# A change to a kernel

A Trainium2 kernel in raw Bass. Each change is traced through the code before it is run; then its result is given, and at the end why.

## The inputs

From the reference program:

~~~python
D_MODEL = 1024
BATCH = 1
SEQ = 1024
DEPTH = 1
DEC_BATCH = 8
DEC_SEQ = 4
PAST_LEN = 1024
PAGE_SIZE = 128
POOL_WIDTH = D_MODEL // 2
POOL_WINDOWS = (2, 4, 8, 16)
POOL_GROUP = POOL_WIDTH // len(POOL_WINDOWS)
POOL_HIST = max(POOL_WINDOWS) - 1
ATTN_WIDTH = D_MODEL - POOL_WIDTH
HEAD_DIM = 64
N_HEADS = ATTN_WIDTH // HEAD_DIM
IDX_HEADS = 4
IDX_DIM = 64
TOPK_MAX = 256
Q_BLOCK = 128
D_FF = 4 * D_MODEL
NORM_EPS = 1e-6
NEG_INF = -1e30
IN_SPLITS = (POOL_WIDTH, ATTN_WIDTH, ATTN_WIDTH, ATTN_WIDTH,
             IDX_HEADS * IDX_DIM, IDX_DIM, IDX_HEADS)
IN_WIDTH = sum(IN_SPLITS)
kernel_name = 'hymba_pool_dsa_hybrid_step'
_drawn_inputs = setup_inputs
def setup_inputs(seed: int = 0) -> dict:
    key = jax.random.key(seed)
    ks = jax.random.split(key, 20)
    n_pages = PAST_LEN // PAGE_SIZE
    n_used = DEC_BATCH * n_pages
    n_pool = (n_used * 5) // 4
    f32 = jnp.float32
    nrm = lambda k, s, sc=1.0: jax.random.normal(k, s, f32) * sc
    page_table = jax.random.permutation(ks[7], n_pool)[:n_used].reshape(DEC_BATCH, n_pages).astype(jnp.int32)
    return {
        'x_prompt': nrm(ks[0], (BATCH, SEQ, D_MODEL)),
        'x_sample': nrm(ks[1], (DEC_BATCH, DEC_SEQ, D_MODEL)),
        'cache_k': nrm(ks[2], (DEPTH, n_pool, PAGE_SIZE, N_HEADS, HEAD_DIM)),
        'cache_v': nrm(ks[3], (DEPTH, n_pool, PAGE_SIZE, N_HEADS, HEAD_DIM)),
        'cache_kidx': nrm(ks[4], (DEPTH, n_pool, PAGE_SIZE, IDX_DIM)),
        'state_pool': nrm(ks[5], (DEPTH, DEC_BATCH, POOL_HIST, POOL_WIDTH)),
        'page_table': page_table,
        'ln1': 1.0 + nrm(ks[8], (DEPTH, D_MODEL), 0.1),
        'w_in': nrm(ks[9], (DEPTH, D_MODEL, IN_WIDTH), D_MODEL ** -0.5),
        'w_pool': nrm(ks[10], (DEPTH, len(POOL_WINDOWS), POOL_GROUP, POOL_GROUP), POOL_GROUP ** -0.5),
        'pool_scale': 1.0 + nrm(ks[11], (DEPTH, POOL_WIDTH), 0.1),
        'w_out': nrm(ks[12], (DEPTH, D_MODEL, D_MODEL), D_MODEL ** -0.5),
        'ln2': 1.0 + nrm(ks[13], (DEPTH, D_MODEL), 0.1),
        'w_ff1': nrm(ks[14], (DEPTH, D_MODEL, D_FF), D_MODEL ** -0.5),
        'w_ff2': nrm(ks[15], (DEPTH, D_FF, D_MODEL), D_FF ** -0.5),
        'ln_f': 1.0 + nrm(ks[16], (D_MODEL,), 0.1),
    }
def setup_inputs(seed=0):
    import zlib
    import numpy as np
    out = dict(_drawn_inputs(seed))
    spreads = {}
    factors = {}
    for name, (base, spread) in spreads.items():
        noise = np.random.default_rng([zlib.crc32(name.encode()), seed]).standard_normal(out[name].shape)
        drawn = base * np.exp(spread * noise) if base else spread * noise
        out[name] = __import__('jax').numpy.asarray(drawn.astype(out[name].dtype))
    for name, factor in factors.items():
        out[name] = (out[name] * factor).astype(out[name].dtype)
    return out
~~~

## The kernel

This version passes the check below. Parts that the changes do not touch are left out, as marked.

~~~python
import concourse.bass as bass
from concourse import mybir
from contextlib import ExitStack
def hymba_pool_dsa_step(nc, x_prompt, x_sample, cache_k, cache_v, cache_kidx, state_pool, page_table,
                        ln1, w_in, w_pool, pool_scale, w_out, ln2, w_ff1, w_ff2, ln_f,
                        y_prompt, y_sample, k_prompt, v_prompt, kidx_prompt, pool_prompt,
                        k_sample, v_sample, kidx_sample, pool_sample):
    F = mybir.dt.float32
    R = mybir.dt.float32r
    I = mybir.dt.int32
    BF = mybir.dt.bfloat16
    U8 = mybir.dt.uint8
    ALU = mybir.AluOpType
    ACT = mybir.ActivationFunctionType
    P = 128
    NP, D = x_prompt.shape[1], x_prompt.shape[2]
    NB, TS = x_sample.shape[0], x_sample.shape[1]
    NS = NB * TS
    T = NP + NS
    KC = D // P
    H, DH = cache_k.shape[3], cache_k.shape[4]
    PAGE = cache_k.shape[2]
    NPG = page_table.shape[1]
    NPOOL = cache_k.shape[1]
    DI = cache_kidx.shape[3]
    AW = H * DH
    PW = state_pool.shape[3]
    HIST = state_pool.shape[2]
# ... lines 29 to 33 left out
    NT = NP // P + 1
    QB = NP // P
# ... lines 36 to 49 left out
    ND = NR - NA
    moff = [P * j * (j + 1) // 2 for j in range(QB + 1)]
    U0, Q0, K0, V0 = 0, PW, PW + AW, PW + 2 * AW
    QI0 = PW + 3 * AW
    KI0 = QI0 + IH * DI
    C4 = AW // P
    N_QI, N_KI, N_U, N_V, N_K, N_Q = 0, 2, 3, 3 + C4, 3 + 2 * C4, 3 + 3 * C4
    N_OUT = 3 + 4 * C4
    N_FF = N_OUT + KC
    FG = 4
    NG = DFF // (FG * P)
    in_cols = ([QI0, QI0 + P, KI0] + [U0 + P * c for c in range(C4)] + [V0 + P * c for c in range(C4)]
               + [K0 + P * c for c in range(C4)] + [Q0 + P * c for c in range(C4)])
    xp = x_prompt[0].rearrange("(t p) d -> t p d", p=P)
    xs_d = x_sample.rearrange("b t d -> (b t) d")
    win = w_in[0].rearrange("(k p) n -> p k n", p=P)
    wout = w_out[0].rearrange("(k p) n -> p k n", p=P)
    wf1 = w_ff1[0].rearrange("(k p) (g c n) -> g c p k n", p=P, c=FG, n=P)
    wf2 = w_ff2[0].rearrange("(g k p) (b n) -> g b p k n", k=FG, p=P, n=2 * P)
    ck = cache_k[0].rearrange("n t h d -> n t (h d)")
    cv = cache_v[0].rearrange("n t h d -> n t (h d)")
    cki = cache_kidx[0]
    kp_o = k_prompt[0, 0].rearrange("(t p) h d -> p t (h d)", p=P)
    vp_o = v_prompt[0, 0].rearrange("(t p) h d -> p t (h d)", p=P)
    kip_o = kidx_prompt[0, 0].rearrange("(t p) d -> p t d", p=P)
    ks_o = k_sample[0].rearrange("b t h d -> (b t) (h d)")
    vs_o = v_sample[0].rearrange("b t h d -> (b t) (h d)")
    kis_o = kidx_sample[0].rearrange("b t d -> (b t) d")
    yp_o = y_prompt[0].rearrange("(t p) d -> t p d", p=P)
    ys_o = y_sample.rearrange("b t d -> (b t) d")
    xp_p = x_prompt[0].rearrange("(t p) d -> p t d", p=P)
    ctx = ExitStack()
    with ctx:
        base = (nc.sbuf_base + 31) // 32 * 32
        def at(name, off, shape, dt):
            return nc.alloc_sbuf_tensor_at(name, shape, dt, offset=base + off, align_bytes=16)
        A_X = 0
        A_Q = A_X + 2 * KC * T * 4
        A_K = A_Q + C4 * T * 4
        A_V = A_K + C4 * T * 4
        A_M = A_V + NT * AW * 4
        A_T = A_M + (moff[QB] + T) * 4
        A_W = A_T + KC * T * 4
        A_S = A_W + 6 * KC * P * 4
        XN = KC * T * 4
        def reg(name, off, n, dt=F):
            return at(name, off, [P, n], dt)
        xn_hi = at("xn_hi", A_X, [P, KC, T], R)
        xn_lo = at("xn_lo", A_X + XN, [P, KC, T], R)
        cc_hi = at("cc_hi", A_X, [P, KC, T], R)
# ... lines 100 to 106 stand in the diff
        kidx_rows = at("kidx_rows", A_K, [P, NB, NPG, DI], F)
        vchunk = at("vchunk", A_K + 2 * T * 4, [P, 2, T], F)
        xrow = at("xrow", A_V, [P, NT, D], F)
        vrow = at("vrow", A_V, [P, NT, AW], F)
        srel = at("srel", A_V, [P, SK], F)
        zqi = at("zqi", A_V + SK * 4, [P, 2, IH, NB * (NS + TS)], F)
        A_KT = A_V + (SK + 2 * IH * NB * (NS + TS)) * 4
        kidxT = at("kidxT", A_KT, [P, 2, NPG // 2 * PAGE], F)
        qswap = at("qswap", A_KT + NPG * PAGE * 4, [P, IH // 2, NS], F)
        XB = NT * P * 4
        xblk = [at(f"xblk{i}", (A_Q + T * 4, A_V)[i // 2] + XB * (i % 2), [P, NT, P], F) for i in range(4)]
        sqacc = at("sqacc", A_V + 2 * XB, [P, NT * P], F)
        sqt = at("sqt", A_V + 3 * XB, [P, TG[0][1]], F)
        assert 3 * XB + TG[0][1] * 4 <= (NT - 1) * AW * 4 and T * 4 + 2 * XB <= C4 * T * 4
        score = at("score", A_M, [P, moff[QB] + T], F)
        SO = moff[QB]
        chunk = [at(f"chunk{c}", A_Q + c * (16 + T) * 4 if c < 2 else A_K + 2 * T * 4 - (4 - c) * (16 + T) * 4,
                    [P, 16 + T], F) for c in range(C4)]
        pwork = [at("pwork0", A_Q + 2 * (16 + T) * 4, [P, 16 + T], F)]
        pooled = at("pooled", A_T, [P, C4, T], F)
        hist = at("hist", A_T, [NB * HIST, PW], F)
        RT = P * first_ranked
        qst = at("qst", A_T, [P, 2, IH, NP - RT], R)
        kst = at("kst", A_T + 2 * IH * (NP - RT) * 4, [P, NP], R)
        kirow = at("kirow", A_T + (2 * IH * (NP - RT) + NP) * 4, [P, NT, DI + IH], F)
        klow = at("klow", A_Q + 3 * T * 4, [P, NP], R)
        A_R = A_T + C4 * T * 4
        krow = at("krow", A_R, [P, 2, NT, P], F)
        pwork.append(at("pwork1", A_R + 2 * NT * P * 4, [P, 16 + T], F))
        A_U = A_R + 2 * NT * P * 4 + (16 + T) * 4
        UT = 16 + NS
        utail = at("utail", A_U, [UT, PW], F)
        ew = at("ew", A_U + PW * 4, [P, 2, NB, HIST + TS], F)
        assert A_T + (2 * IH * (NP - RT) + NP + NT * (DI + IH)) * 4 <= A_U + PW * 4
        assert A_U + PW * 4 + 2 * NB * (HIST + TS) * 4 <= A_T + KC * T * 4
        sjunk = [at("sjunk0", A_Q + 3 * (16 + T) * 4, [P, SK], BF),
                 at("sjunk1", A_Q + 3 * (16 + T) * 4 + SK * 2, [P, P * (QB - 1)], BF)]
        assert A_Q + 3 * (16 + T) * 4 + SK * 2 + P * (QB - 1) * 2 <= A_K + 2 * T * 4 - 2 * (16 + T) * 4
        cum = at("cum", A_R + 2 * NT * P * 4, [P, SK], F)
        eq = at("eq", A_U, [P, SK], BF)
        prob = at("prob", A_T, [P, 4, NP], F)
        probT = at("probT", A_T + 4 * NP * 4, [P, 2, NP], F)
        PB = BG * AW * 4
        page = [at(f"page{i}", A_T + (KC * T * 4 - PB if i == 0 else PB * (i - 1)), [P, BG, AW], F) for i in range(PS)]
        assert 6 * NP * 4 <= KC * T * 4 - PB and (PS - 1) * PB + C4 * NS * 4 <= KC * T * 4 - PB
        sampT = at("sampT", A_T + (PS - 1) * PB, [P, C4, NS], F)
        w_att = at("w_att", A_T, [P, C4, D], F)
        smp_sb = at("smp_sb", A_T + C4 * D * 4, [P, D], F)
        assert (C4 + 1) * D * 4 <= (PS - 1) * PB
        pageT = at("pageT", A_V, [P, 2, BG, C4, PAGE], F)
        assert 2 * PB <= (NT - 1) * AW * 4
        zq = at("zq", A_M, [P, C4, NB, H, TS], F)
        sorow = at("sorow", A_M, [P, AW], F)
        sprob = at("sprob", A_M + C4 * NB * HQ * 4, [P, G, SK], F)
        sprobT = at("sprobT", A_M + (C4 * NB * HQ + G * SK) * 4, [P, G, NPG + 1, P], F)
# ... lines 162 to 167 left out
        yrow = at("yrow", A_V, [P, NT - 1, D], F)
        ysrow = at("ysrow", A_V + 4 * HS, [NS, D], F)
        assert (NT - 1) * D * 4 <= 2 * HS and D * 4 <= 3 * TG[0][1] * 4 and A_V + 4 * HS + 3 * TG[0][1] * 4 <= A_W
# ... lines 171 to 174 left out
        wl_hi = [at(f"wl_hi{i}", A_X + 2 * i * WB, [P, KC * P], R) for i in range(FG)]
        wl_lo = [at(f"wl_lo{i}", A_X + (2 * i + 1) * WB, [P, KC * P], R) for i in range(FG)]
        ygT = at("ygT", A_X + XN, [P, KC, T], F)
# ... lines 178 to 190 left out
        g1 = sm("g1", [P, KC])
        g2 = sm("g2", [P, KC])
        lnfc = sm("lnfc", [P, KC])
        pscale = sm("pscale", [P, C4])
        onorm = at("onorm", small[0], [P, 2, 2, P], F)
        hroot = at("hroot", small[0], [P, TG[0][1]], F)
        wpool = sm("wpool", [P, C4, P])
        pages = sm("pages", [1, NB * NPG], I)
# ... lines 199 to 242 left out
        take("hist", 6)
# ... lines 244 to 286 left out
            for hf in range(n_half(j)):
                take(("pT", i, hf), 4 + turns % 2)
                turns += 1
        for q in range(NU // 2):
            take(("o", q), 6 + q % 2)
        def on_act(i, hf):
            return hf == 0 and (n_half(heads[i][0]) == 2 or i % 2 == 0)
        for g in range(G):
            for p in range(NPG):
                for j in range(BG):
                    take(("kT", g, p, j), 3 + j)
            for i in range(3):
                take(("sqk", g, i), i)
        for g in range(G):
            for i in range(3):
                take(("spT", g, i), 3 + i)
            if g == 0:
                for k in range(3):
                    take(("proj", N_OUT, k), 3 * (N_OUT % 2) + k)
            take(("so", g), 7 - g)
            take(("soT", g), 7 - g)
        for n in range(N_OUT + 1, N_FF):
            plan_proj(n)
        for i in range(2):
            take(("smp", i), 6 + i)
        take(("R", 0), 6)
        take("smpT", 4)
        take(("R", 1), 7)
        take(("R", 2), 6)
        ff_base = list(uses)
        FPS = 6
        LB = 2 + FPS * (NG - 1)
        LT = 4
        last_tiles = [(g, i, m) for g in range(3) for i in range(FG) for m in range(2)]
        for b in range(6):
            uses[b] += LB
        for q in range(len(last_tiles)):
            uses[q % LT] += 1
        for g in range(2):
            take(("ssqy", g), 7)
            for t in range(*TT[g]):
                for i in range(2):
                    take(("yT", t, i), 4 + (2 * t + i) % 3)
        for name, b in (((6, 0), 4), ((7, 0), 5), ((8, 0), 6), ((6, 1), 0), ((7, 1), 1), ((8, 1), 2)):
            take(("yT",) + name, b)
        take(("ssqy", 2), 7)
        def sem(name):
            return ctx.enter_context(nc.semaphore(name))
# ... lines 335 to 340 stand in the diff
        s_rt = sem("root")
        s_rs = sem("rstd_steps")
        s_xsc = sem("rows_scaled")
        s_hi = sem("norm_high")
        s_w = [sem(f"weights_loaded{s}") for s in range(2)]
        s_whi, s_wlo = sem("weights_high"), sem("weights_low")
        s_kwz = sem("kiwi_padding")
        s_qhi, s_qlo, s_qst = sem("queries_high"), sem("queries_low"), sem("queries_doubled")
        s_kid, s_klo, s_kid_dma = sem("kidx_high"), sem("kidx_low"), sem("kidx_stacked")
        s_krow = [sem(f"krow_stored{s}") for s in range(2)]
        s_store = sem("stored")
        s_wq, s_ws = sem("head_weights"), sem("sample_weights")
        s_relu = sem("score_relu")
        s_diag = sem("scores_causal")
        s_mask01 = sem("plain_masks")
        s_kl = sem("kidx_loaded")
        s_qsw = sem("queries_swapped")
        s_zqi = sem("zqi_made")
        s_sm = sem("sample_masked")
        s_cst = sem("search_constants")
        s_bs = sem("search_steps")
        s_cand = sem("candidate_set")
        s_acnt = sem("scalar_counts")
        s_psc = sem("pool_scale_shared")
        s_iota = sem("iota_made")
        s_mask = sem("mask_ready")
        s_mrk, s_msum = sem("mask_ties_ranked"), sem("mask_summed")
        s_pad = sem("chunk_padding")
        s_hl = sem("hist_loaded")
        s_rc = sem("window_shares")
        s_ut = sem("u_rows")
        s_uw = sem("u_times_window")
        s_pw = sem("pool_steps")
        s_pooled = sem("pooled")
        s_pst = sem("pool_stored")
        s_phi = sem("pool_high")
        s_nm = sem("negated_max")
        s_exp = sem("exp_done")
        s_rd = sem("denominator")
        s_rb = sem("denominator_spread")
        s_pvu = sem("unit_values_done")
        s_osh = sem("attention_shares")
        s_ohi, s_olo = sem("attention_high"), sem("attention_low")
        s_pg = [sem(f"page_loaded{s}") for s in range(PS)]
        s_watt = sem("w_att_loaded")
        s_pv = sem("page_used")
        s_zq = sem("zq_made")
        s_rep = sem("rep_made")
        s_wqp = sem("head_weights_part")
        s_sx = sem("sample_max")
        s_sT = sem("sample_columns")
        s_xb = [sem(f"x_block{i}") for i in range(4)]
        s_one = sem("ones_made")
        s_sqd, s_sqa, s_sqs = sem("h_squares"), sem("h_squares_added"), sem("sample_squares")
        s_nh, s_nl = sem("h_high"), sem("h_low")
        s_hm, s_hr, s_hi2 = sem("h_mean"), sem("h_root"), sem("h_inverse_root")
        s_hv, s_hn = sem("h_inverse"), sem("h_newton")
        s_fs, s_fh, s_fl = sem("mlp_square"), sem("mlp_high"), sem("mlp_low")
        s_lf = sem("lnf_loaded")
        s_ypad = sem("y_padding")
        s_ysq, s_ysa, s_yg = sem("y_squares"), sem("y_squares_added"), sem("y_gained")
        s_yo = sem("y_out")
        def wait_full(eng, name):
            b, u = plan[name]
            eng.wait_ge(full[b], u + 1)
            return bank[b]
        def wait_evac(eng, name):
            b, u = plan[name]
            eng.wait_ge(free[b], u + 1)
        def begin(pe, name):
            b, u = plan[name]
            if u:
                pe.wait_ge(free[b], u)
            return bank[b]
        def fullof(name):
            return full[plan[name][0]]
        def freeof(name):
            return free[plan[name][0]]
        def w_load(sp, n):
            if n >= 2:
                sp.wait_ge(s_wlo, n - 1)
            dst = w_raw[n % 2][:, :].rearrange("p (k n) -> p k n", k=KC)
            if n < N_OUT:
                c0 = in_cols[n]
                w = min(P, w_in.shape[2] - c0)
                sp.dma_start(dst[:, :, 0:w], win[:, :, c0:c0 + w]).then_inc(s_w[n % 2], 16)
            else:
                c0 = P * (n - N_OUT)
                sp.dma_start(dst, wout[:, :, c0:c0 + P]).then_inc(s_w[n % 2], 16)
        ROUNDS = 31
        def rows_of(j):
            if j == QB:
                return score[0:NS, SO:SO + SK], NS, SK
            return score[:, moff[j]:moff[j + 1]], P, P * (j + 1)
        block = ctx.enter_context(nc.Block())
        @block.sync
        def _(sp):
# ... lines 438 to 446 stand in the diff
            for b in range(NB):
                if b == 2:
                    w_load(sp, 2)
                for p in range(NPG):
                    pages_in(kidx_rows[:, b, p, :], cki, b, p, s_kl)
            for n in range(3, N_OUT + 2):
                w_load(sp, n)
                if n == N_V + 3:
                    wait_evac(sp, "utail")
                    n0 = UT - NS - HIST
                    sp.dma_start(pool_prompt[0, 0], utail[n0:n0 + HIST, :]).then_inc(s_pst, 16)
                    for b in range(NB):
                        r = UT - NS + TS * b
                        sp.dma_start(pool_sample[0, b, HIST - TS:HIST, :], utail[r:r + TS, :]).then_inc(s_pst, 16)
                    sp.dma_start(pool_sample[0, :, 0:HIST - TS, :], state_pool[0, :, TS:HIST, :]).then_inc(s_pst, 16)
            def unit_load(i):
                src, g, p = (ck, cv)[i // (G * NPG)], i // NPG % G, i % NPG
                if i == 0:
                    sp.wait_ge(s_mask, NR)
                    sp.wait_ge(s_krow[0], 6 * 16)
                    sp.wait_ge(s_krow[1], 4 * 16)
                if i == 1:
                    sp.wait_ge(s_pvu, NU)
                if PS <= i < PS + G * NPG:
                    wait_full(sp, ("kT", (i - PS) // NPG, (i - PS) % NPG, BG - 1))
                elif i >= PS:
                    sp.wait_ge(s_pv, i - PS + 1 - G * NPG)
                for j in range(BG):
                    pages_in(page[i % PS][:, j, :], src, g * BG + j, p, s_pg[i % PS])
            def x_load(n):
                c = slice(P * n, P * n + P)
                i = n if n < 2 else 2 + n % 2
                sp.dma_start(xblk[i][:, 0:NT - 1, :], xp_p[:, :, c]).then_inc(s_xb[i], 16)
                sp.dma_start(xblk[i][0:NS, NT - 1, :], xs_d[:, c]).then_inc(s_xb[i], 16)
            for i in range(G * NPG):
                unit_load(i)
            sp.wait_ge(s_zq, 1 + 2 * C4)
            x_load(0)
            x_load(1)
            for i in range(G * NPG):
                if i % 3 == 0:
                    w_load(sp, N_OUT + 2 + i // 3)
                unit_load(G * NPG + i)
                if i == 3:
                    wait_full(sp, ("sqk", 1, 2))
                    x_load(2)
                    x_load(3)
                if i in (10, 13):
                    n = 4 + (i - 10) // 3
                    wait_full(sp, ("proj", N_OUT + n - 2, 2))
                    x_load(n)
            for n in (KC - 2, KC - 1):
                wait_full(sp, ("proj", N_OUT + n - 2, 2))
                x_load(n)
            sp.wait_ge(s_pv, G * NPG)
            sp.dma_start(w_att[:, :, :], wout[:, C4:KC, :]).then_inc(s_watt, 16)
            sp.dma_start(lnfc[:, :], ln_f.rearrange("(k p) -> p k", p=P), allow_slow_non_contiguous=True).then_inc(s_lf, 16)
            def up_load(s, i, n0, back):
                n = n0 + i
                sp.wait_ge(s_wlo, n - 1 + 8 * back)
                dst = w_raw[n % 2][:, :].rearrange("p (k n) -> p k n", k=KC)
                sp.dma_start(dst, wf1[s, i]).then_inc(s_w[n % 2], 16)
            def down_load(s, i, n0, back):
                n = n0 + i
                sp.wait_ge(s_wlo, n - 1 + 8 * back)
                dst = w_raw[n % 2][:, :].rearrange("p (k n) -> p k n", k=FG)
                sp.dma_start(dst, wf2[s, i]).then_inc(s_w[n % 2], 16)
            for i in range(FG):
                up_load(0, i, N_FF, 0)
            with sp.Fori(0, NG - 1) as r:
# ... lines 517 to 522 left out
            for t in range(NT):
                for i in range(2):
                    wait_evac(sp, ("yT", t, i))
                dst, src = (yp_o[t], yrow[:, t, :]) if t < NT - 1 else (ys_o, ysrow[:, :])
                sp.dma_start(dst, src).then_inc(s_yo, 16)
        @block.gpsimd
        def _(pool):
# ... lines 530 to 629 left out
            def pool_part(c, i):
                src, es = chunk[c][:, :], ext[:, c]
                cur, ecur = (src, es) if i == 0 else (pwork[(i - 1) % 2][:, :], ew[:, (i - 1) % 2])
                if i == 0:
                    if c == 0:
                        wait_evac(pool, "hist")
# ... lines 636 to 703 left out
            nc.gpsimd.memset(ones[:, :], 1.0).then_inc(s_one, 1)
            for n in range(N_OUT + 2, N_FF):
                proj_split(n)
            def ff_split(n, last_use):
                pool.wait_ge(s_w[n[0] % 2], n[1])
                pool.wait_ge(*last_use)
                nc.gpsimd.tensor_tensor(w_hi[n[0] % 2][:, :], w_raw[n[0] % 2][:, :], zero_w, ALU.add).then_inc(s_whi, 1)
                pool.wait_ge(s_whi, n[2])
                nc.gpsimd.tensor_tensor(w_lo[n[0] % 2][:, :], w_raw[n[0] % 2][:, :],
                                        w_hi[n[0] % 2][:, :].bitcast(F), ALU.subtract).then_inc(s_wlo, 1)
            def block_no(n, r):
                return n, 16 * (n // 2 + 1) + 64 * r, n + 1 + 8 * r
            def up_last(i, r, base_):
                b = 3 * (i % 2) + 2
                return full[b], ff_base[b] + base_ + i // 2 + 1 + FPS * r
            def down_last(i, r, base_):
                return full[5], ff_base[5] + base_ + i + 1 + FPS * r
            def proj_last(n):
                b, u = plan[("proj", n, 2)]
                return full[b], u + 1
            for i in range(FG):
                if i == 1:
                    pool.wait_ge(s_nl, 3 * KC)
                ff_split(block_no(N_FF + i, 0), proj_last(N_FF + i - 2) if i < 2 else up_last(i - 2, 0, 0))
            def step_split(n0, r, prev_down, base_):
                for i in range(FG):
                    if i < 2:
                        last = prev_down[i]
                    else:
                        last = up_last(i - 2, r, base_)
                    ff_split(block_no(n0 + i, r), last)
                for i in range(FG):
                    last = up_last(i + 2, r, base_) if i < 2 else down_last(i - 2, r, base_ + 2)
                    ff_split(block_no(n0 + FG + i, r), last)
            step_split(N_FF + FG, 0, [up_last(2, 0, 0), up_last(3, 0, 0)], 2)
            with pool.Fori(0, NG - 2) as r:
                step_split(N_FF + FG + 8, r, [down_last(2, r, 4), down_last(3, r, 4)], 2 + FPS)
            n0 = N_FF + FG + 8 * (NG - 1)
            pool.wait_ge(full[5], ff_base[5] + LB - 2)
            for i in range(FG):
                n = n0 + i
                pool.wait_ge(s_w[n % 2], 16 * (n // 2 + 1))
                nc.gpsimd.tensor_tensor(wl_hi[i][:, :], w_raw[n % 2][:, :], zero_w, ALU.add).then_inc(s_whi, 1)
                pool.wait_ge(s_whi, n + 1)
                nc.gpsimd.tensor_tensor(wl_lo[i][:, :], w_raw[n % 2][:, :], wl_hi[i][:, :].bitcast(F),
                                        ALU.subtract).then_inc(s_wlo, 1)
            pool.wait_ge(full[5], ff_base[5] + LB)
# ... lines 751 to 765 stand in the diff
                a, b_ = TB[i]
                for t in range(a, b_):
                    act.wait_ge(s_x[t], 16)
                    if nsq[0]:
                        act.wait_ge(s_sq, nsq[0])
                    nc.scalar.activation(sqjunk[0:rows[t], :], xrow[0:rows[t], t, :], ACT.Square,
                                         accum_out=ssq[0:rows[t], t:t + 1]).then_inc(s_sq, 1)
                    nsq[0] += 1
                act.wait_ge(s_ms, nrs[0] + 1)
                nc.scalar.activation(nrm[:, 1, a:b_], nrm[:, 0, a:b_], ACT.Sqrt).then_inc(s_rt, 1)
                nrs[0] += 1
            def high(i):
# ... lines 778 to 785 stand in the diff
                                         scale=g1[:, k:k + 1]).then_inc(s_hi, 1)
            def root(name, g):
                c = slice(*TT[g])
                wait_evac(act, name)
                nc.scalar.activation(nrm[:, 1, c], nrm[:, 0, c], ACT.Sqrt).then_inc(s_rt, 1)
            def evac(name, dst, src):
                wait_full(act, name)
                nc.scalar.activation(dst, src, ACT.Copy).then_inc(freeof(name), 1)
            def proj_out(n, dst):
                for g, (t0, w) in enumerate(TG):
                    b = plan[("proj", n, g)][0]
                    evac(("proj", n, g), dst[:, t0:t0 + w], bank[b][:, 0:w])
            def rows_out(n, dst):
                for i, (a, b_) in enumerate(TB):
                    b = plan[("rows", n, i)][0]
                    if i < 2:
# ... lines 802 to 811 stand in the diff
            proj_out(1, qiT[:, 1, :])
            for g in range(3):
                wait_evac(act, ("proj", 0, g))
                wait_evac(act, ("proj", 1, g))
            wait_full(act, "hist")
            qh = qst[:, 0].rearrange("p (c u) n -> p c u n", u=2)
            for u in range(2):
                r = slice(DI * u, DI * u + DI)
                nc.scalar.activation(qh[r, :, u, :], qiT[r, 0:2, RT:NP], ACT.Copy).then_inc(s_qhi, 1)
            wait_full(act, ("xT", 1, 2, KC - 1))
            act.dma_start(qswap[DI:2 * DI, :, :], qiT[0:DI, 0:2, NP:T]).then_inc(s_qsw, 16)
            act.dma_start(qswap[0:DI, :, :], qiT[DI:2 * DI, 0:2, NP:T]).then_inc(s_qsw, 16)
            proj_out(2, qiT[:, 2, :])
            for g in range(3):
                wait_evac(act, ("proj", 2, g))
            nc.scalar.activation(kst[0:DI, :], qiT[0:DI, 2, 0:NP], ACT.Copy).then_inc(s_kid, 1)
            for i, (a, b_) in enumerate(TB):
                name = ("rows", N_KI, i)
                if i < 2:
                    evac(name, kirow[:, a:b_, :], bank[plan[name][0]][:, :].rearrange("p (t n) -> p t n", n=P)[:, :, 0:DI + IH])
                else:
                    evac(name, kirow[0:NS, NT - 1, :], bank[plan[name][0]][0:NS, 0:DI + IH])
            for i in range(3):
                wait_evac(act, ("rows", N_KI, i))
            act.dma_start(kip_o, kirow[:, 0:NT - 1, 0:DI]).then_inc(s_krow[0], 16)
            act.dma_start(kis_o, kirow[0:NS, NT - 1, 0:DI]).then_inc(s_krow[0], 16)
            act.wait_ge(s_wq, 1)
            for h in range(IH):
                act.dma_start(ws[NS * h:NS * h + NS, :], wq[0:NS, NT - 1, h:h + 1]).then_inc(s_ws, 16)
            for b in range(NB):
                name = ("kidxT", b)
                evac(name, kidxT[:, b % 2, :], bank[plan[name][0]][:, :])
            for j, h, hf, c, w in scored:
                if h > 0:
                    ps = wait_full(act, ("score", j, h, hf))
                    nc.scalar.activation(ps[:, 0:w], ps[:, 0:w], ACT.Relu).then_inc(s_relu, 1)
            for i in range(3):
                w = 512 if i < 2 else NS
                name = ("ssum", i)
                evac(name, score[0:NS, SO + 512 * i:SO + 512 * i + w], bank[plan[name][0]][0:NS, 0:w])
            counted = [0]
            def count():
                it = counted[0]
                if it == ROUNDS:
                    return
                counted[0] += 1
                act.wait_ge(s_cand, it + 1)
                for i in range(NA):
# ... lines 860 to 863 left out
                    nc.scalar.activation(sjunk[i % 2][0:r, 0:n], v, ACT.Sign, bias=cand[0:r, ND + i:ND + i + 1].bitcast(F),
                                         scale=-1.0, accum_out=cnt[0:r, ND + i:ND + i + 1]).then_inc(s_acnt, 1)
            def proj_count(n, dst):
                for g, (t0, w) in enumerate(TG):
                    b = plan[("proj", n, g)][0]
                    if N_U <= n < N_V:
                        c = n - N_U
                        wait_full(act, ("proj", n, g))
                        nc.scalar.activation(pooled[:, c, t0:t0 + w], bank[b][:, 0:w], ACT.Copy, scale=float(2 << c)).then_inc(s_uw, 1)
# ... lines 873 to 917 left out
            for c in range(C4):
                for g, (t0, w) in enumerate(TG):
                    ps = wait_full(act, ("pool", c, g))
                    nc.scalar.activation(cc_hi[:, c, t0:t0 + w], ps[:, 0:w], ACT.Identity,
                                         scale=pscale[:, c:c + 1]).then_inc(s_phi, 1)
# ... lines 923 to 931 left out
            def exps(u):
                for i in (2 * u, 2 * u + 1):
                    j, h = heads[i]
                    act.wait_ge(s_nm, i + 1)
                    nc.scalar.activation(prob[:, i % 4, 0:P * (j + 1)], prob[:, i % 4, 0:P * (j + 1)], ACT.Exp,
                                         bias=nmx[:, i % 4:i % 4 + 1], scale=DH ** -0.5,
# ... lines 938 to 963 left out
            def s_exp_(g):
                act.wait_ge(s_nm, len(heads) + g + 1)
                nc.scalar.activation(sprob[:, g, :], sprob[:, g, :], ACT.Exp, bias=nmx[:, g:g + 1], scale=DH ** -0.5,
# ... lines 967 to 1006 left out
            def h_high(g):
# ... lines 1008 to 1010 left out
                for k in range(KC):
                    nc.scalar.activation(hn_hi[:, k, t0:t0 + w], acc[:, k, t0:t0 + w], ACT.Identity,
                                         scale=g2[:, k:k + 1]).then_inc(s_nh, 1)
# ... lines 1014 to 1050 left out
            def ff_high(slot, q0, base_, r):
                tiles = [(i, g) for i in range(FG) for g in range(3)]
                for q in range(len(tiles) + 1):
                    if q < len(tiles):
# ... lines 1055 to 1057 left out
                        nc.scalar.activation(relu[:, q % 3, 0:w], relu[:, q % 3, 0:w], ACT.Square, scale=-0.5).then_inc(s_fs, 1)
# ... lines 1059 to 1075 left out
            def y_out(t):
# ... lines 1077 to 1080 left out
                nc.scalar.activation(dst, ps[0:rows[t], :], ACT.Identity, scale=nrm[0:rows[t], 4, t:t + 1]).then_inc(freeof(name), 1)
            for q, (g, i, m) in enumerate(last_tiles):
# ... lines 1083 to 1089 left out
                nc.scalar.activation(ygT[:, e, t0:t0 + w], acc[:, e, t0:t0 + w], ACT.Identity,
                                     scale=lnfc[:, e:e + 1]).then_inc(s_yg, 1)
                if g and e == 2:
                    root(("ssqy", g - 1), g - 1)
                if g and e >= 5:
                    y_out(3 * (g - 1) + e - 5)
            root(("ssqy", 2), 2)
            for t in range(*TT[2]):
                y_out(t)
            act.wait_ge(s_yo, 16 * NT)
            act.wait_ge(s_store, 2 * 16)
            act.wait_ge(s_pst, (NB + 2) * 16)
            act.wait_ge(s_krow[0], 6 * 16)
            act.wait_ge(s_krow[1], 4 * 16)
        @block.vector
        def _(dve):
            nrs, nms = [0], [0]
            def step_rs(ins):
                ins.then_inc(s_rs, 1)
                nrs[0] += 1
                dve.wait_ge(s_rs, nrs[0])
            def newton(c):
                dve.wait_ge(s_rt, nms[0])
                step_rs(nc.vector.reciprocal(nrm[:, 2, c], nrm[:, 1, c]))
                step_rs(nc.vector.tensor_tensor(nrm[:, 3, c], nrm[:, 2, c], nrm[:, 2, c], ALU.mult))
                step_rs(nc.vector.tensor_tensor(nrm[:, 3, c], nrm[:, 3, c], nrm[:, 0, c], ALU.mult))
                step_rs(nc.vector.tensor_scalar(nrm[:, 3, c], nrm[:, 3, c], -0.5, 1.5, ALU.mult, ALU.add))
                step_rs(nc.vector.tensor_tensor(nrm[:, 4, c], nrm[:, 3, c], nrm[:, 2, c], ALU.mult))
            def scale(i):
                a, b_ = TB[i]
                dve.wait_ge(s_sq, b_)
                c = slice(a, b_)
                nc.vector.tensor_scalar(nrm[:, 0, c], ssq[:, c], 1.0 / D, EPS, ALU.mult, ALU.add).then_inc(s_ms, 1)
                nms[0] += 1
                dve.wait_ge(s_ms, nms[0])
                newton(c)
                for t in range(a, b_):
                    v = xrow[0:rows[t], t, :]
                    nc.vector.tensor_scalar(v, v, nrm[0:rows[t], 4, t:t + 1], None, ALU.mult).then_inc(s_xsc, 1)
            def low(i):
                a, b_ = TB[i]
                n = sum(rows[a:b_])
                for k in range(KC):
                    name = ("xT", 1, i, k)
                    dve.wait_ge(s_hi, i * KC + k + 1)
                    nc.vector.scalar_tensor_tensor(xn_lo[:, k, P * a:P * a + n], bank[k][:, 0:n], g1[:, k:k + 1],
                                                   xn_hi[:, k, P * a:P * a + n].bitcast(F), ALU.mult,
                                                   ALU.subtract).then_inc(freeof(name), 1)
            def mean(name, g):
                ps = wait_full(dve, name)
# ... lines 1140 to 1157 stand in the diff
            qh = qst[:, 0].rearrange("p (c u) n -> p c u n", u=2)
            for u in range(2):
                r = slice(DI * u, DI * u + DI)
                dve.wait_ge(s_qhi, u + 1)
                nc.vector.tensor_tensor(ql[r, :, u, :], qiT[r, 0:2, RT:NP], qh[r, :, u, :].bitcast(F),
                                        ALU.subtract).then_inc(s_qlo, 1)
            dve.wait_ge(s_kid, 1)
            nc.vector.tensor_tensor(klow[0:DI, :], qiT[0:DI, 2, 0:NP], kst[0:DI, :].bitcast(F), ALU.subtract).then_inc(s_klo, 1)
            for i in range(3):
                wait_evac(dve, ("rows", N_KI, i))
            nc.vector.memset(wq[:, NT - 1, :], 0.0).then_inc(s_wqp, 1)
            nc.vector.tensor_copy(wq[:, 0:NT - 1, :], kirow[:, 0:NT - 1, DI:DI + IH]).then_inc(s_wqp, 1)
            dve.wait_ge(s_wqp, 2)
            nc.vector.tensor_copy(wq[0:NS, NT - 1, :], kirow[0:NS, NT - 1, DI:DI + IH]).then_inc(s_wq, 1)
            dve.wait_ge(s_wq, 1)
            dve.wait_ge(s_ws, IH * 16)
            for i in range(3):
                ps = wait_full(dve, ("ssc", i))
                if i < 2:
                    dst = srel[:, 0:NPG * PAGE].rearrange("p (q u t) -> p u q t", u=2, t=PAGE)[:, i]
                    src = ps[:, :].rearrange("p (q t) -> p q t", t=PAGE)
                else:
                    dst, src = srel[:, NPG * PAGE:SK], ps[:, 0:NS]
                nc.vector.tensor_scalar(dst, src, 0.0, ws[:, 0:1], ALU.max, ALU.mult).then_inc(free[i], 1)
            relus = 0
            for j, h, hf, c, w in scored:
                name = ("score", j, h, hf)
                dst = score[:, moff[j] + c:moff[j] + c + w]
                if h == 0:
                    ps = wait_full(dve, name)
                    nc.vector.tensor_scalar(dst, ps[:, 0:w], 0.0, wq[:, j, 0:1], ALU.max, ALU.mult).then_inc(freeof(name), 1)
                else:
                    relus += 1
                    dve.wait_ge(s_relu, relus)
                    wait_evac(dve, ("score", j, h - 1, hf))
                    nc.vector.scalar_tensor_tensor(dst, bank[plan[name][0]][:, 0:w], wq[:, j, h:h + 1], dst,
                                                   ALU.mult, ALU.add).then_inc(freeof(name), 1)
            dve.wait_ge(s_diag, len(ranked))
            dve.wait_ge(s_sm, 2)
            dve.wait_ge(s_cst, 2 * NR + 2)
            steps = [0]
            def step(ins):
                ins.then_inc(s_bs, 1)
                steps[0] += 1
            def after(n):
                if steps[0] > n:
                    dve.wait_ge(s_bs, steps[0] - n)
# ... lines 1205 to 1302 left out
            for c in range(C4):
                for g, (t0, w) in enumerate(TG):
                    name = ("pool", c, g)
                    dve.wait_ge(s_phi, 3 * c + g + 1)
                    nc.vector.scalar_tensor_tensor(cc_lo[:, c, t0:t0 + w], bank[plan[name][0]][:, 0:w], pscale[:, c:c + 1],
# ... lines 1308 to 1312 left out
            def masked(name, dst, mask, w, m):
                ps = wait_full(dve, name)
                nc.vector.tensor_tensor_reduce(out=dst, in0=ps[:, 0:w], in1=mask, scale=1.0, scalar=-3.0e38,
# ... lines 1316 to 1414 left out
            def h_low(g):
                t0, w = TG[g]
                for k in range(KC):
                    dve.wait_ge(s_nh, KC * g + k + 1)
                    nc.vector.scalar_tensor_tensor(hn_lo[:, k, t0:t0 + w], acc[:, k, t0:t0 + w], g2[:, k:k + 1],
                                                   hn_hi[:, k, t0:t0 + w].bitcast(F), ALU.mult, ALU.subtract).then_inc(s_nl, 1)
            def h_mean(g):
                w = TG[g][1]
                ps = wait_full(dve, ("R", g))
                nc.vector.tensor_scalar(ps[:, 0:w], ps[:, 0:w], 1.0 / D, EPS, ALU.mult, ALU.add).then_inc(s_hm, 1)
# ... lines 1425 to 1506 left out
            def y_out(t):
                name = ("yT", t, 1)
                ps = wait_full(dve, name)
                dst = yrow[:, t, 512:D] if t < NT - 1 else ysrow[:, 512:D]
# ... lines 1511 to 1529 left out
        def _(pe):
# ... lines 1531 to 1568 left out
            pe.wait_ge(s_hl, 16)
            ps = begin(pe, "hist")
            for c in range(C4):
                last = nc.tensor.transpose(ps[:, NB * HIST * c:NB * HIST * (c + 1)], hist[:, P * c:P * c + P],
# ... lines 1573 to 1629 left out
            for c in range(C4):
                pe.wait_ge(s_pooled, c + 1)
                for g, (t0, w) in enumerate(TG):
                    name = ("pool", c, g)
                    ps = begin(pe, name)
                    mm(ps[:, 0:w], wpool[:, c, :], pooled[:, c, t0:t0 + w], True, True).then_inc(fullof(name), 1)
# ... lines 1636 to 1910 left out
_INS = ['x_prompt', 'x_sample', 'cache_k', 'cache_v', 'cache_kidx', 'state_pool', 'page_table', 'ln1', 'w_in', 'w_pool',
        'pool_scale', 'w_out', 'ln2', 'w_ff1', 'w_ff2', 'ln_f']
def kernel(**inputs):
# ... lines 1914 to 1926 left out
    hist, pw = inputs['state_pool'].shape[2:]
    outs = [xp, xs, (depth, xp[0], xp[1], heads, dh), (depth, xp[0], xp[1], heads, dh), (depth, xp[0], xp[1], di),
            (depth, xp[0], hist, pw), (depth, xs[0], xs[1], heads, dh), (depth, xs[0], xs[1], heads, dh),
            (depth, xs[0], xs[1], di), (depth, xs[0], hist, pw)]
# ... lines 1931 to 1935 left out
~~~

## The check

Each version is built for the chip and then run in the instruction-level simulator with its race detector on. The run must end, and the outputs must be finite and agree with the reference within bounds. A version can fail by a data race, a semaphore race, a deadlock, NaN or inf, wrong values, a read of memory that it has not written, or a refusal by the build. The simulator fills memory that was never written with NaN and refuses most reads of bytes that still belong to an earlier tile.

## Change 1, to the kernel above

~~~diff
--- before.py
+++ after.py
@@ -100,7 +100,7 @@
         cc_lo = at("cc_lo", A_X + XN, [P, KC, T], R)
         hn_hi = at("hn_hi", A_X, [P, KC, T], R)
         hn_lo = at("hn_lo", A_X + XN, [P, KC, T], R)
-        sqjunk = at("sqjunk", A_X, [P, D], F)
+        sqjunk = at("sqjunk", A_M, [P, D], F)
         qiT = at("qiT", A_Q, [P, 3, T], F)
         qT = at("qT", A_Q, [P, C4, T], F)
         kT = at("kT", A_K, [P, C4, T], F)
@@ -335,6 +335,7 @@
         full = [sem(f"bank{b}_full") for b in range(8)]
         free = [sem(f"bank{b}_free") for b in range(8)]
         s_const, s_ident = sem("const_loaded"), sem("ident_made")
+        s_page, s_gain = sem("page_table_loaded"), sem("gain_loaded")
         s_x = [sem(f"x_loaded{t}") for t in range(NT)]
         s_sq = sem("squares_summed")
         s_ms = sem("mean_square")
@@ -438,9 +439,16 @@
             for t in range(NT):
                 src = xp[t] if t < NT - 1 else xs_d
                 sp.dma_start(xrow[0:rows[t], t, :], src).then_inc(s_x[t], 16)
+            sp.dma_start(g1[:, :], ln1[0].rearrange("(k p) -> p k", p=P), allow_slow_non_contiguous=True).then_inc(s_gain, 16)
             w_load(sp, 0)
+            sp.dma_start(pages[0:1, :], page_table.rearrange("b p -> (b p)").rearrange("(a n) -> a n", a=1)).then_inc(s_page, 16)
             w_load(sp, 1)
-            sp.wait_ge(s_const, 5 * 16)
+            sp.dma_start(hist[:, :], state_pool[0].rearrange("b t c -> (b t) c")).then_inc(s_hl, 16)
+            sp.dma_start(g2[:, :], ln2[0].rearrange("(k p) -> p k", p=P), allow_slow_non_contiguous=True).then_inc(s_const, 16)
+            sp.dma_start(pscale[:, :], pool_scale[0].rearrange("(k p) -> p k", p=P),
+                         allow_slow_non_contiguous=True).then_inc(s_const, 16)
+            sp.dma_start(wpool[:, :, :], w_pool[0].rearrange("g c d -> c g d")).then_inc(s_const, 16)
+            sp.wait_ge(s_page, 16)
             def pages_in(dst, src, b, p, sem_):
                 r = sp.value_load(pages[0:1, b * NPG + p:b * NPG + p + 1], min_val=0, max_val=NPOOL - 1)
                 sp.dma_start(dst, src[bass.ds(r, 1)].rearrange("o t d -> (o t) d")).then_inc(sem_, 16)
@@ -751,15 +759,6 @@
             nc.gpsimd.memset(ysq[:, T:NT * P], 0.0).then_inc(s_ypad, 1)
         @block.scalar
         def _(act):
-            act.dma_start(g1[:, :], ln1[0].rearrange("(k p) -> p k", p=P),
-                          allow_slow_non_contiguous=True).then_inc(s_const, 16)
-            act.dma_start(g2[:, :], ln2[0].rearrange("(k p) -> p k", p=P),
-                          allow_slow_non_contiguous=True).then_inc(s_const, 16)
-            act.dma_start(pscale[:, :], pool_scale[0].rearrange("(k p) -> p k", p=P),
-                          allow_slow_non_contiguous=True).then_inc(s_const, 16)
-            act.dma_start(wpool[:, :, :], w_pool[0].rearrange("g c d -> c g d")).then_inc(s_const, 16)
-            act.dma_start(pages[0:1, :], page_table.rearrange("b p -> (b p)").rearrange("(a n) -> a n", a=1)).then_inc(s_const, 16)
-            act.dma_start(hist[:, :], state_pool[0].rearrange("b t c -> (b t) c")).then_inc(s_hl, 16)
             act.wait_ge(s_ident, 4)
             nsq, nhi, nrs = [0], [0], [0]
             def squares(i):
@@ -778,8 +777,8 @@
                 a, b_ = TB[i]
                 n = sum(rows[a:b_])
                 if i == 0:
-                    act.wait_ge(s_const, 5 * 16)
-                    act.wait_ge(s_sq, nsq[0])
+                    act.wait_ge(s_gain, 16)
+                act.wait_ge(s_sq, nsq[0])
                 for k in range(KC):
                     ps = wait_full(act, ("xT", 1, i, k))
                     nc.scalar.activation(xn_hi[:, k, P * a:P * a + n], ps[:, 0:n], ACT.Identity,
@@ -802,10 +801,12 @@
                         evac(("rows", n, i), dst[:, a:b_, :], bank[b][:, :].rearrange("p (t n) -> p t n", n=P))
                     else:
                         evac(("rows", n, i), dst[0:NS, NT - 1, :], bank[b][0:NS, 0:P])
-            for i in range(3):
-                squares(i)
-            for i in range(3):
-                high(i)
+            squares(0)
+            squares(1)
+            high(0)
+            squares(2)
+            high(1)
+            high(2)
             evac("hist", ext[:, :, :, 0:HIST],
                  bank[6][:, 0:C4 * NB * HIST].rearrange("p (c b t) -> p c b t", c=C4, b=NB))
             proj_out(0, qiT[:, 0, :])
@@ -1140,18 +1141,20 @@
                 nc.vector.tensor_scalar(nrm[:, 0, slice(*TT[g])], ps[:, 0:3], 1.0 / D, EPS, ALU.mult,
                                         ALU.add).then_inc(freeof(name), 1)
                 nms[0] += 1
-            for i in range(3):
-                scale(i)
+            scale(0)
+            scale(1)
+            low(0)
+            scale(2)
+            low(1)
+            low(2)
             dve.wait_ge(s_iota, 1)
             for c in range(C4):
                 nc.vector.tensor_scalar(rcnt[:, c, :], count16[:, :], float(2 << c), 1.0 / (2 << c),
                                         ALU.min, ALU.mult).then_inc(s_rc, 1)
-            for i in range(3):
-                low(i)
             dve.wait_ge(s_rc, C4)
             for c in range(C4):
                 nc.vector.reciprocal(rcnt[:, c, :], rcnt[:, c, :]).then_inc(s_rc, 1)
-            dve.wait_ge(s_const, 5 * 16)
+            dve.wait_ge(s_const, 3 * 16)
             for c in range(C4):
                 nc.vector.tensor_scalar(pscale[:, c:c + 1], pscale[:, c:c + 1], 1.0 / (2 << c), None, ALU.mult).then_inc(s_psc, 1)
             ql = qst[:, 1].rearrange("p (c u) n -> p c u n", u=2)
~~~

### Trace

1. Hunks in order.
 - `sqjunk` ([128, 1024] fp32, 4096 bytes per partition) moves from A_X to A_M.
 - Two semaphores, `s_page` and `s_gain`, are added.
 - The sync queue gains the loads of `g1` (`s_gain`), `pages` (`s_page`), `hist` (`s_hl`), and `g2`, `pscale`, `wpool` (`s_const`). Its wait becomes `s_page` 16.
 - The scalar block loses its six loads.
 - `high(i)` waits on `s_gain` when i is 0, and on `s_sq` for every i.
 - The scalar order becomes squares 0, squares 1, high 0, squares 2, high 1, high 2.
 - The vector order becomes scale 0, scale 1, low 0, scale 2, low 1, low 2, then the `rcnt` work. Its constant wait becomes `s_const` 3*16.

2. Semaphore totals. `s_const` now gets three increments of 16, so 48. The vector wait is 3*16 = 48, the full total, so no partial count can satisfy it. The Trainium skill ("DMA: Bandwidth & Descriptors") warns that an intermediate value does not tell which bytes landed. `s_gain` and `s_page` have one DMA each and are waited at 16. `s_hl` still has one DMA, and `pe.wait_ge(s_hl, 16)` fits. No printed line waits on `s_const` at 80 any more.

3. Are readers of the moved loads still ordered?
 - `pages` is read only by `value_load` on sync, after `sp.wait_ge(s_page, 16)`.
 - `g1` is read by `high`: the i = 0 call waits on `s_gain`, and later calls follow it on the same engine. `low(i)` reads `g1` after `s_hi` reaches i*8+k+1, which comes after the `s_gain` wait.
 - `pscale` is read and rewritten on vector after the 48 wait.
 - `hist` is read by the transpose after `s_hl`.

4. The scalar engine used to wait for all five constants; now it waits only for `g1`. It reads `pscale` in the pool evacuation and `g2` in `h_high`. Does either outrun its DMA? Vector passes the `s_const` 48 wait before it computes `wq`, and the scalar block has `act.wait_ge(s_wq, 1)` before its `ws` DMAs. That wait therefore carries the landing of `g2`, `pscale` and `wpool` to scalar, well ahead of both reads. PE's `wpool` read follows the score stage as well: it waits `s_pooled`, and pooled values for c come after scalar's `N_U` scaling (`s_uw`), which stands after the `s_wq` wait. The lines from `s_uw` to `s_pooled` are left out. The scaled `pscale` is signalled by `s_psc`; the wait on it is left out and unchanged.

5. Destination bytes of the moved loads. `hist` sits at A_T and takes 2048 bytes. The first printed overwriter is `qst`, whose first scalar write stands after `wait_full(act, "hist")`. Vector's `ql` follows `s_qhi`. Moving the load's issuing queue leaves that order intact. `g1`, `g2`, `pscale`, `wpool` and `pages` are in the small area, and no earlier writer is printed.

6. Group bounds. NT = 9. A bank of 512 fp32 holds four 128-wide tiles, so TB is taken as (0,4), (4,8), (8,9), as `rows_out` suggests.

7. Scalar and vector walked together.
 - squares(0): `s_sq` reaches 4. Scalar waits `s_ms` 1; vector scale(0) waits `s_sq` 4 and raises `s_ms` to 1. Scalar's Sqrt raises `s_rt` to 1, newton runs, and four rows raise `s_xsc` to 4.
 - squares(1): `s_sq` 8, `s_ms` 2, `s_rt` 2, then `s_xsc` 8.
 - high(0): `s_gain` 16, `s_sq` 8, then the full waits on banks 0..7; `s_hi` rises 1..8. low(0) follows at 1..8 and frees each bank.
 - squares(2): `s_sq` 9, and a wait for `s_ms` 3. Vector reaches scale(2) after low(0), which needs only `s_hi` 8, already issued. `s_ms` 3, `s_rt` 3, `s_xsc` 9.
 - high(1) with `s_hi` 9..16 and low(1); high(2) with 17..24 and low(2).
 No cycle exists between these two engines.

8. Can PE break that? high(0) needs the group 0 transposes before `s_xsc` can reach 9. If PE waited for all nine rows before its first transpose, low(0), high(0) and PE would form a cycle. That wait lies in lines 1531 to 1568, left out. The bank reuse by k across groups fits a per-group wait but does not prove it. This remains open.

9. PSUM sharing. Scalar reads bank k in high, and vector reads it only after `s_hi`. PE rewrites it only after low's increment of `freeof(name)`. Scale and squares touch no PSUM. No collision arises from the interleave.

10. Newton's state. `nrm` columns a:b_ are disjoint per group, and each `step_rs` waits for its own completion, so the stale `[P,1]` read that the Trainium skill ("VectorE: DVE Perf Modes") describes is avoided. `nms` and `s_rt` stay paired at 1, 2, 3.

11. `sqjunk`. high(0) writes `xn_hi` at A_X before squares(2) runs; with the old address, squares(2) would write over it. At A_M the two are apart. Each Square waits for the previous `s_sq`, so its own rewrites are ordered. The new `s_sq` waits in high(1) and high(2) ask for 9, which is met.

12. Who else writes A_M + 0..4095? `score` columns 0..1023 lie there: moff[1] = 128, moff[2] = 384, moff[3] = 768. Vector's score writes follow its `s_sq` 9 wait. Scalar's sample writes start at SO = 4608 columns, byte 18432, outside. `zq`, `sorow` and `sprob` are attention-stage data. Gpsimd is the unseen party: `s_mask01` ("plain_masks") hints at masks for unranked blocks 0 and 1, columns 0..383. If gpsimd fills them at the start, after the `s_ident` increments that scalar waits for, nothing printed orders them against the squares. If it fills them after a weight split that waits on projection use, they are ordered. Those lines, in 530 to 629, are left out, so no fault can be asserted.

13. `rcnt` work after low(2): the wait for `s_iota` 1 depends on gpsimd alone in the printed lines. The reciprocals still wait `s_rc` 4. On sync, the kidx page loads start after `s_page`, and `w_load(sp, 2)` waits `s_wlo` 1, fed by weight load 0, issued earlier. Nothing closes a loop.

14. Weighing. The printed lines balance in counts and ordering. The riskiest new access is `sqjunk` on A_M; against score writes it is closed by `dve.wait_ge(s_sq, b_)` in `scale(2)`. Two residual risks are a gpsimd mask fill over the same bytes, a race, and a PE wait on all rows, a deadlock. The forecast is a pass, with the race as the leading alternative.

Verdict before the run: it passes the check (chance of passing: 70 in 100).

### Result

The version failed with a data race.

~~~text
RaceCondition: Single-core race (core 0)
WRITE(sqjunk_55) without proper synchronization with prior op WRITE(xrow_61) that updates x_loaded4 to 16, but this WRITE only waited on x_loaded4 >= 0. The prior op is SDMA packets on HWDGE queue of SP (qSPDynamicHW) engines 0,1,2,3,4,5,6,7,8,9,10,11,12,13,14,15 (#4 on engine 0).
Prior Instruction I-181 :  SP DMACopy out=[dt.float32@xrow_61_set+4096:[[9216, 128], [1, 1024]]] in=[dt.float32@in_x_prompt_dram_set+524288:[[1024, 128], [1, 1024]]] queue=qSPDynamicHW mode=Copy oob_is_err=True cce_op=AluOpType.bypass single_packet=False ant_dge_precooked=True  update:S[x_loaded4]+=16
Current Instruction I-3790 : ACT Activation wait:S[x_loaded0]>=16 out=[dt.float32@sqjunk_55_set:[[1024, 128], [1, 1024]], dt.float32@ssq_141_set:[[9, 128], [1, 1]]] in=[dt.float32@xrow_61_set:[[9216, 128], [1, 1024]], 0, 1, 0] func=ActivationFunctionType.Square  update:S[squares_summed]++1
~~~

## Trying a fix

The message sets scalar's Square write of `sqjunk`, which waits only `x_loaded0`, against SP's load of `xrow` row 4 (offset 4096 elements), which raises `x_loaded4` to 16. The change moved `sqjunk` to A_M, inside `xrow`. A_M is A_V + 9*512*4 = A_V + 18432, while `xrow` spans 9*1024*4 = 36864 bytes from A_V. The 4096 bytes therefore cover row 4's second half and row 5's first half, still being loaded during squares(0). Waiting on `s_x` would not help, because the squares would destroy the rows. The scratch needs bytes outside both `xrow` and `xn_hi`/`xn_lo`. `xrow` ends at A_M + 18432 = A_M + moff[QB]*4; the sample scores' 1056 columns there hold 4224 bytes, and their printed first writer is scalar's later `ssum` copy.

~~~diff
--- before.py
+++ after.py
@@ -101,5 +101,5 @@
         hn_hi = at("hn_hi", A_X, [P, KC, T], R)
         hn_lo = at("hn_lo", A_X + XN, [P, KC, T], R)
-        sqjunk = at("sqjunk", A_M, [P, D], F)
+        sqjunk = at("sqjunk", A_M + moff[QB] * 4, [P, D], F)
         qiT = at("qiT", A_Q, [P, 3, T], F)
         qT = at("qT", A_Q, [P, C4, T], F)
~~~

The scratch starts exactly where `xrow` ends and stops 128 bytes before A_W, so no row load, norm output or weight shares its bytes. Scalar's `ssum` copies follow the `s_sq` 9 waits in `high(1)` and `high(2)`. Two risks remain: a left-out early use of those score columns, which is unlikely, and a left-out PE wait on all nine rows, which would now show as a deadlock. Together they leave a pass the likelier outcome. Chance of passing: 84 in 100.

The patched version passed the check.

The run confirms that `sqjunk` above `xrow` removes the race; the patched version was not run on a chip. The patch cures the fault by separating bytes, adds no wait and keeps the interleaved order. The forecast's "128 bytes before A_W" is false: the scratch ends at A_M + 22528, 128 bytes before A_T. The forecast guessed that left-out lines make no early use of those columns.

## Why change 1 failed

The rule that decides the case is in the message: a write must be ordered with a load still in flight to the same bytes, and a Square waits only for the load of its own tile. Before the change `sqjunk` lay at A_X, over `xn_hi`, where no printed load lands, and every Square came before `high(0)`, which waited on `s_sq`.

A chip would be harmed, by the code's addresses (not run): a Square after the load replaces half of tile 4 and half of tile 5 with squares. A load landing later overwrites only junk, but the Squares of tiles 4 and 5 wait for their own loads and write the junk again.

The trace in hindsight. Step 12 went wrong. It asked "Who else writes A_M + 0..4095?" and listed `score`, `zq`, `sorow` and `sprob`, all of them placed from A_M upward. It did not check whether a tensor placed at A_V ends at or before A_M; `xrow` does not, since the A_V region was sized for rows of AW = 512 and `xrow` has rows of D = 1024. The operand was in view: each Square reads `xrow` and writes `sqjunk`.

About the new address, step 11 checked only that `xn_hi` and the junk are apart, and that rewrites of the junk are ordered. Step 14 then closed the riskiest access against score writes, the wrong neighbour, and its alternative race, a gpsimd mask fill, is not the one reported. The PE wait left open in step 8 is unchanged in the patched version, which ended its run, so it causes no deadlock there.

To carry over. When a hand-placed scratch buffer moves to another region, compare its new bytes with the byte range of every tensor that is live then, those that start below the new address included, starting with the input of the instruction that writes the buffer, instead of trusting the region names.
